# A change to a kernel

A Trainium2 kernel in raw Bass. Each change is traced through the code before it is run; then its result is given, and at the end why.

## The inputs

From the reference program:

~~~python
D_MODEL = 1024
BATCH = 1
SEQ = 512
DEPTH = 1
N_META = 16
EPS = 1e-6
ROPE_THETA = 10000.0
GLA_HEADS = 4
GLA_DK = 64
GLA_DV = 128
GLA_LOWRANK = 16
GLA_GATE_NORM = 16.0
GLA_CHUNK = 64
DSA_HEADS = 8
DSA_HD = 64
IDX_HEADS = 8
IDX_HD = 64
TOPK_MAX = 256
Q_BLOCK = 128
D_FF = 2816
GLA_WIDTH = GLA_HEADS * GLA_DV
DSA_WIDTH = DSA_HEADS * DSA_HD
MIX_WIDTH = GLA_WIDTH + DSA_WIDTH
IN_SIZES = (GLA_HEADS * GLA_DK, GLA_HEADS * GLA_DK, GLA_WIDTH, GLA_WIDTH, GLA_LOWRANK,
            DSA_WIDTH, DSA_WIDTH, DSA_WIDTH, IDX_HEADS * IDX_HD, IDX_HD, IDX_HEADS)
IN_COLS = sum(IN_SIZES)
kernel_name = "hymba_gla_dsa_macaron"
_drawn_inputs = setup_inputs
def setup_inputs(seed: int = 0) -> dict:
    key = jax.random.key(seed)
    ks = jax.random.split(key, 20)
    f32 = jnp.float32
    def w(k, shape, fan_in):
        return jax.random.normal(k, shape, f32) * (fan_in ** -0.5)
    def gain(k, shape):
        return 1.0 + 0.02 * jax.random.normal(k, shape, f32)
    return {
        "x": jax.random.normal(ks[0], (BATCH, SEQ, D_MODEL), f32),
        "meta_tokens": jax.random.normal(ks[1], (N_META, D_MODEL), f32),
        "ffn1_norm": gain(ks[2], (DEPTH, D_MODEL)),
        "ffn1_w_gate": w(ks[3], (DEPTH, D_MODEL, D_FF), D_MODEL),
        "ffn1_w_up": w(ks[4], (DEPTH, D_MODEL, D_FF), D_MODEL),
        "ffn1_w_down": w(ks[5], (DEPTH, D_FF, D_MODEL), D_FF),
        "mix_norm": gain(ks[6], (DEPTH, D_MODEL)),
        "w_in": w(ks[7], (DEPTH, D_MODEL, IN_COLS), D_MODEL),
        "gla_w_a2": w(ks[8], (DEPTH, GLA_LOWRANK, GLA_HEADS * GLA_DK), GLA_LOWRANK),
        "gla_b_a": 0.01 * jax.random.normal(ks[9], (DEPTH, GLA_HEADS * GLA_DK), f32),
        "gla_head_norm": gain(ks[10], (DEPTH, GLA_DV)),
        "w_out": w(ks[11], (DEPTH, MIX_WIDTH, D_MODEL), MIX_WIDTH),
        "ffn2_norm": gain(ks[12], (DEPTH, D_MODEL)),
        "ffn2_w_gate": w(ks[13], (DEPTH, D_MODEL, D_FF), D_MODEL),
        "ffn2_w_up": w(ks[14], (DEPTH, D_MODEL, D_FF), D_MODEL),
        "ffn2_w_down": w(ks[15], (DEPTH, D_FF, D_MODEL), D_FF),
        "final_norm": gain(ks[16], (D_MODEL,)),
    }
def setup_inputs(seed=0):
    import zlib
    import numpy as np
    out = dict(_drawn_inputs(seed))
    spreads = {}
    factors = {'ffn1_norm': 4.279,
     'mix_norm': 2.689,
     'gla_b_a': 8.0,
     'gla_head_norm': 6.431,
     'ffn2_norm': 7.825,
     'final_norm': 2.857}
    for name, (base, spread) in spreads.items():
        noise = np.random.default_rng([zlib.crc32(name.encode()), seed]).standard_normal(out[name].shape)
        drawn = base * np.exp(spread * noise) if base else spread * noise
        out[name] = __import__('jax').numpy.asarray(drawn.astype(out[name].dtype))
    for name, factor in factors.items():
        out[name] = (out[name] * factor).astype(out[name].dtype)
    return out
~~~

## The kernel

This version passes the check below. Parts that the changes do not touch are left out, as marked.

~~~python
import math
from contextlib import ExitStack
import concourse.bass as bass
from concourse import mybir
F32 = mybir.dt.float32
F32R = mybir.dt.float32r
U8 = mybir.dt.uint8
ALU = mybir.AluOpType
ACT = mybir.ActivationFunctionType
AX_X = mybir.AxisListType.X
P = 128
D = 1024
KT = D // P
META, SEQ = 16, 512
TOK = META + SEQ
HALF = TOK // 2
# ... lines 17 to 19 left out
GLA_HEADS, DK, DV = 4, 64, 128
HD = 64
HEADS = 8
TOPK = min(256, SEQ // 4)
# ... lines 24 to 29 left out
GROUPS = [(0, 8), (8, 8), (16, FT - 16)]
FFN_UNITS = 2 * FT + KT * len(GROUPS)
C_GQK, C_GV, C_GR, C_GA, C_DQK, C_DV, C_IQ, C_IK = 0, 512, 1024, 1536, 1552, 2576, 3088, 3600
N_GA, N_IKW, G_COL = 16, HD + HEADS, 96
M_IQ, M_IKW, M_GV, M_DQK, M_DV, M_GQK, M_GR, MIX_UNITS = 0, 4, 5, 9, 17, 21, 25, 29
N_DQK = 8
U_FFN1 = 0
U_MIX = U_FFN1 + FFN_UNITS
# ... lines 38 to 40 left out
BLK = [(0, TOPK)] + [(TOPK + 100 * i, 100) for i in range((TOK - TOPK) // 100)]
SEEN = [s + n for s, n in BLK]
MASK_AT = [sum(SEEN[:b]) for b in range(len(BLK))]
WIN = [(w, min(P, TOK - w)) for w in range(0, TOK, P)]
# ... lines 45 to 48 left out
RC_BLK = [4, 5, 6, 7, 8]
OUT_HALVES = [(4, 2), (4, 3), (4, 0), (4, 1), (0, 0), (0, 1), (0, 2), (0, 3)]
# ... lines 51 to 62 left out
def build(nc, x, meta, ffn1, ffn2, mix_norm, w_in, w_a2, b_a, head_norm, w_out, final_norm,
          cos_t, sin_t, out):
    ctx = ExitStack()
    with ctx:
        def sb(name, shape, dt=F32, scope=ctx):
            return scope.enter_context(nc.sbuf_tensor(name, shape, dt))
        def sem(name):
            return ctx.enter_context(nc.semaphore(name))
        ps = ctx.enter_context(nc.psum_tensor("ps", [P, 8, 512], F32))
# ... lines 72 to 81 left out
        ident = sb("ident", [P, P])
# ... lines 83 to 88 left out
        scrap = sb("scrap", [P, 1])
        n_orow = len(WIN) * GLA_HEADS
        pick = sb("pick", [P, 2 * n_orow - 1])
        ffn_scope = ExitStack()
        ah = sb("ah", [P, KT, TOK], F32R, ffn_scope)
        al = sb("al", [P, KT, TOK], F32R, ffn_scope)
        xin = sb("xin", [P, 5, D], F32, ffn_scope)
        ffn_scope.close()
        pja = sb("pja", [P, 8, TOK])
# ... lines 98 to 104 stand in the diff
        ikga = sb("ikga", [P, 2, TOK])
        ik, ga = ikga[:, 0, :], ikga[:, 1, :]
        gb = sb("gb", [P, 2, TOK])
        tri = sb("tri", [P, P])
        lvm = sb("lvm", [P, len(LEVELS), P], U8)
        S = t1[:, 0:GLA_HEADS * DV].rearrange("p (g n) -> p g n", g=GLA_HEADS)
        small = sb("small", [P, 112])
        rcol = small[:, 0:10]
        iwt = small[:, 16:48]
        orow = t0[0:len(WIN) * GLA_HEADS, 0:P]
        rout = small[:, 76:80]
        top8 = [small[:, 96:104], small[:, 104:112]]
        elast = small[:, 56:66]
        wa2 = sb("wa2", [N_GA, 2, P])
        iqs, iq_lo = ah, al[:, 0:4, :]
        index_scope = ExitStack()
        iks = sb("iks", [P, 2, TOK], F32R, index_scope)
        index_scope.close()
        gla_scope = ExitStack()
        xa = sb("xa", [P, 2, TOK], F32, gla_scope)
        xb = sb("xb", [P, 2, TOK], F32, gla_scope)
        gv = sb("gv", [P, 5, 512], F32, gla_scope)
        gla_scope.close()
# ... lines 128 to 137 stand in the diff
        oT = dv[:, :, :].rearrange("p c n -> p (c n)")[:, 0:4 * TOK].rearrange("p (a n) -> p a n", a=4)
        nba = small[:, 48:50]
        def at_win(w):
            width = WIN[w][1]
# ... lines 142 to 165 left out
        tok_turned, tok_kept, v_kept = sem("tok_turned"), sem("tok_kept"), sem("v_kept")
# ... lines 167 to 169 left out
        z_done, gate_neg, gate_abs, gate_exp, gate_ln, gate_g, gate_cum = (
            sem("z_done"), sem("gate_neg"), sem("gate_abs"), sem("gate_exp"), sem("gate_ln"), sem("gate_g"),
            sem("gate_cum"))
        zq_zero, picked = sem("zq_zero"), sem("picked")
        gqk_scaled, lv_diff, lv_exp, lv_x, lv_mm, at_done = (
            sem("gqk_scaled"), sem("lv_diff"), sem("lv_exp"), sem("lv_x"), sem("lv_mm"), sem("at_done"))
        kd_turned, kd_kept, s_mm, s_new, o_mm = (
            sem("kd_turned"), sem("kd_kept"), sem("s_mm"), sem("s_new"), sem("o_mm"))
        o_sq, o_sum, o_var, o_inv, o_rstd, gr_kept, gr_silu, o_spread, m_hi, m_lo = (
            sem("o_sq"), sem("o_sum"), sem("o_var"), sem("o_inv"), sem("o_rstd"), sem("gr_kept"),
# ... lines 180 to 187 stand in the diff
        g_hi, g_lo = sem("g_hi"), sem("g_lo")
        o_gated, o_normed, tri_done, nba_done = sem("o_gated"), sem("o_normed"), sem("tri_done"), sem("nba_done")
        at_act, h_early, out_even, sq2_done = sem("at_act"), sem("h_early"), sem("out_even"), sem("sq2_done")
# ... lines 191 to 203 left out
        def keep_x(eng, n):
            c, w = x_cols(n)
            eng.wait_ge(x_turned, n + 1)
            src = ps[:, n % 8, 0:4 * w].rearrange("p (k n) -> p k n", k=4)
            dst = h[:, 4 * (n % 2):4 * (n % 2) + 4, c:c + w]
            if n % 2 == 1:
                eng.activation(dst, src, ACT.Copy).then_inc(x_kept_act, 1)
            else:
                eng.tensor_copy(dst, src).then_inc(x_kept, 1)
        x_kept_act, sq0_done = sem("x_kept_act"), sem("sq0_done")
        def keep_y(eng, half):
            eng.wait_ge(rstd_done, 4)
            for t in range(4):
                eng.wait_ge(y_turned, 4 * half + t + 1)
                src, dst = ps[:, 4 * half + t, :], xin[:, t, 512 * half:512 * half + 512]
                if half:
                    eng.activation(dst, src, ACT.Copy, scale=rout[:, t:t + 1]).then_inc(y_kept_act, 1)
                else:
                    eng.tensor_scalar(dst, src, rout[:, t:t + 1], None, ALU.mult).then_inc(y_kept, 1)
# ... lines 223 to 254 left out
        def pe_mixer(pe, product, product_k, norm_product):
            for m in range(5):
# ... lines 257 to 260 left out
                rows = G_COL + N_GA if m == M_IKW else P
# ... lines 262 to 280 left out
            def out_mm(n, k, dd, c):
                k0, pair = OUT_HALVES[n]
# ... lines 283 to 338 left out
            for n, (b, hd) in enumerate(INDEX):
                q = index_pair(n)
                if n == 0:
                    pe.wait_ge(v_kept, 1)
# ... lines 343 to 347 left out
                else:
                    if n == 3:
                        pe.wait_ge(v_kept, 2)
                    pe.wait_ge(relu_done, n - 2)
                s, w = BLK[b]
                for a, (k0, kn) in enumerate(key_parts(b)):
                    kn = max(kn, 256)
# ... lines 355 to 376 left out
            for q in range(4):
                v_unit(M_DV, q, BLK)
            def fill_step(n):
                m, k = divmod(n, KT)
                u = U_MIX + FILL_UNITS[m]
                if k == 0:
                    pe.wait_ge(w_split, u + RING + 1)
                    if m == 0:
                        pe.wait_ge(v_kept, 4)
                    else:
                        fill_kept(pe, m - 1)
# ... lines 388 to 400 stand in the diff
                if t >= 2:
                    turn_free(pe, t - 2)
                for c in range(b + 1):
                    sc, wc = BLK[c]
# ... lines 405 to 429 stand in the diff
                    pe.wait_ge(w_split, u + RING + 1)
                for k in range(k0, k1):
                    mm = product_k(u % RING, 6, P, xh, xl, k, KT, k, 1)
                if k1 == KT:
                    mm.then_inc(w_used, 1)
            pe.wait_ge(q_roped, 8)
            pe.wait_ge(pj_kept, 5 + N_DQK)
# ... lines 437 to 461 stand in the diff
                for w in (2 * c, 2 * c + 1):
                    for t in range(2):
                        mm = pe.transpose(ps[:, c, (2 * (w % 2) + t) * P:(2 * (w % 2) + t + 1) * P],
                                          kdx[:, t, w * P:(w + 1) * P], ident[:, :])
                mm.then_inc(kd_turned, 1)
            n = 0
            for g in range(NLV):
# ... lines 469 to 471 left out
                else:
                    if g == 1:
                        gate_steps(2, 4, KT)
                        turn_kd(0)
                        turn_kd(1)
                    elif g == 2:
                        pe.wait_ge(gr_kept, 3)
                        gate_steps(3, 0, 4)
                    elif g == 3:
                        gate_steps(3, 4, KT)
# ... lines 482 to 484 left out
                        out_step(0, g - 4)
                    pe.wait_ge(lv_x, 3 * g)
                    if g == 2:
# ... lines 488 to 497 stand in the diff
                        s, width = WIN[w]
                        if g == 0:
                            for hd in range(GLA_HEADS):
# ... lines 501 to 511 left out
            pe.wait_ge(at_done, AT_DVE)
# ... lines 513 to 556 left out
            pe.wait_ge(o_gated, 2 * len(WIN))
# ... lines 558 to 580 left out
        def key_parts(b):
            n = SEEN[b]
            return [(0, n)] if n <= 512 else [(0, HALF), (HALF, n - HALF)]
        def key_view(ap, b):
            return ap if SEEN[b] <= 512 else halves(ap)
        def key_psum(b, w, bank):
            return ps[0:w, bank, 0:SEEN[b]] if SEEN[b] <= 512 else ps[0:w, bank:bank + 2, 0:HALF]
        o_square = [xb, gq]
        ATT_ORDER = [4, 3, 2, 1, 0]
        N_ATT = HEADS * len(BLK)
        def att_step(n):
# ... lines 592 to 598 stand in the diff
            if n_head % HEADS == 3 and n_head > HEADS:
                TURNS.append((False, n_head // HEADS - 1))
        TURNS.append((False, len(BLK) - 1))
        FILL_UNITS = [M_GQK, M_GQK + 1, M_GQK + 2, M_GQK + 3, M_GR, M_GR + 1]
        def fill_kept(eng, m):
            if m < 4:
                eng.wait_ge(gqk_scaled, m + 1)
            else:
                eng.wait_ge(gr_kept, m - 3)
        def by_dve(n):
            return n % 2 == 0
        def probs_kept(eng, n):
            eng.wait_ge(pt_dve if by_dve(n) else pt_act, n // 2 + 1)
        def turn_free(eng, t):
            is_head, n = TURNS[t]
# ... lines 614 to 620 stand in the diff
            eng.wait_ge(p_turned, n + 1)
            if n >= 3:
                eng.wait_ge(pv_done, n - 2)
            src, dst = ps[:, 4 + t % 2, 0:(b + 1) * w], pt[:, n % 3, 0:(b + 1) * w]
            if by_dve(n):
                eng.tensor_copy(dst, src).then_inc(pt_dve, 1)
            else:
                eng.activation(dst, src, ACT.Copy).then_inc(pt_act, 1)
# ... lines 629 to 635 stand in the diff
                act.activation(halves(dst), ps[0:rows, bank:bank + 2, 0:HALF], ACT.Copy).then_inc(pj_kept, 1)
            def keep_v(dst, m0, blocks, cols, first):
                act.wait_ge(w_used, U_MIX + m0 + 3 + RING + 1)
# ... lines 639 to 647 stand in the diff
                if m == 1:
                    root(1)
                if m < 4:
                    keep(2 * m, iq[:, m, :], P, U_MIX + m)
                elif m == 4:
                    keep(0, ik[0:HD, :], HD, U_MIX + m)
            for m in range(4):
                act.wait_ge(rope_done, m + 1)
                for e in range(2):
                    rows = slice(HD * e, HD * (e + 1))
                    act.activation(iqs[rows, 2 * m + e, :], iq[rows, m, :], ACT.Copy).then_inc(iq_his, 1)
            hi(U_MIX + M_GV + 2)
            act.wait_ge(rope_done, 5)
            act.activation(iks[0:HD, 0, :], ik[0:HD, :], ACT.Copy).then_inc(ik_his, 1)
# ... lines 662 to 674 left out
            for t in range(2):
                act.wait_ge(z_done, t + 1)
                z = ps[:, 4 + 2 * t:6 + 2 * t, 0:HALF]
                act.activation(halves(t01[:, t, :]), z, ACT.Relu, scale=-1.0, bias=nba[:, t:t + 1]).then_inc(gate_neg, 1)
                act.activation(halves(gb[:, t, :]), z, ACT.Abs, bias=ba[:, t:t + 1]).then_inc(gate_abs, 1)
            hi(u + 2)
            hi(u + 3)
            for r in range(N_DQK):
                if r >= 2:
                    hi(u + r + 2)
                keep(2 * (r % 4), pjb[:, r, :], P, u + r)
                if r == 1:
                    act.wait_ge(gate_abs, 2)
                    act.activation(gb[:, :, :], gb[:, :, :], ACT.Exp, scale=-1.0).then_inc(gate_exp, 1)
                if r == 2:
                    act.wait_ge(gate_exp, 1)
# ... lines 691 to 697 stand in the diff
            def probs(n):
# ... lines 699 to 729 stand in the diff
                    n = steps_before(g) + k
                    g4, c = GLA_HEADS * len(ws), ws[0] * GLA_HEADS * P
                    act.wait_ge(lv_mm, n + 1)
                    for m in range(P // (2 * b)):
                        rows = slice(2 * b * m, 2 * b * m + b)
                        src = ps[rows, lv_bank(n), 0:g4 * P // 2].rearrange("p (g m b) -> p g m b", g=g4, b=b)
                        dst = AT[rows, c:c + g4 * P].rearrange("p (g m a b) -> p g m a b", g=g4, a=2, b=b)
                        last = act.activation(dst[:, :, m, 1, :], src[:, :, m, :], ACT.Copy)
                    last.then_inc(at_act, 1)
            def kd_keep(c):
                act.wait_ge(kd_turned, c + 1)
                act.activation(kdt[:, 2 * c:2 * c + 2, :, :], ps[:, c, :].rearrange(
                    "p (w t n) -> p w t n", w=2, t=2), ACT.Copy).then_inc(kd_kept, 1)
# ... lines 743 to 745 left out
            for g in range(2, NLV):
# ... lines 747 to 749 left out
                if g == 5:
                    act.activation(qe, gb[:, :, :], ACT.Exp, scale=-1.0 / GATE_NORM).then_inc(qe_exp, 1)
                    act.activation(elast.rearrange("p (t w) -> p t w", t=2)[:, :, 0:FULL_WIN],
                                   gb[:, :, P - 1:FULL_WIN * P:P], ACT.Exp, scale=-1.0 / GATE_NORM).then_inc(el_exp, 1)
# ... lines 754 to 756 left out
            act.wait_ge(at_done, AT_DVE)
# ... lines 758 to 772 left out
            for hd in range(GLA_HEADS):
                act.wait_ge(o_normed, hd + 1)
                act.activation(ah[:, 4 + hd, META:TOK], oT[:, hd, META:TOK], ACT.Copy).then_inc(g_hi, 1)
            hi(U_OUT + 7)
            for d in range(KT):
# ... lines 778 to 782 left out
                act.activation(t01[:, d % 2, META:TOK], h[:, d, META:TOK], ACT.Square).then_inc(sq2_done, 1)
        def dve_mixer(dve, prep, prep_lo):
            dve.wait_ge(rstd_done, 2)
            dve.wait_ge(mix_loaded, 48)
            dve.tensor_tensor(cosr, cosr, rstd[:, :], ALU.mult).then_inc(tables_done, 1)
            dve.tensor_tensor(sinr, sinr, rstd[:, :], ALU.mult).then_inc(tables_done, 1)
# ... lines 789 to 817 left out
            for hd in range(HEADS):
                m, e = divmod(hd, 2)
                rows = slice(HD * e, HD * (e + 1))
                dve.wait_ge(iq_his, hd + 1)
                dve.tensor_tensor(iq_lo[rows, m, :], iq[rows, m, :], iqs[rows, hd, :].bitcast(F32),
                                  ALU.subtract).then_inc(iq_los, 1)
            dve.wait_ge(w_used, U_MIX + M_GV + 3 + RING + 1)
            for b in range(2, len(WIN)):
                n = WIN[b][1]
                dve.tensor_scalar(gv[0:n, b, :], ps[0:n, V_BANKS[M_GV][b], :], rcol[0:n, RC_WIN[b]:RC_WIN[b] + 1], None,
                                  ALU.mult).then_inc(v_kept_dve, 1)
            for n, (b, hd) in enumerate(INDEX):
# ... lines 830 to 834 left out
                if hd == 0:
                    dve.tensor_scalar(sc, r, weight, None, ALU.mult).then_inc(acc_done, 1)
                else:
                    dve.wait_ge(acc_done, n - 1)
                    dve.scalar_tensor_tensor(out=sc, in0=r, scalar=weight, in1=sc, op0=ALU.mult,
                                             op1=ALU.add).then_inc(acc_done, 1)
            dve.wait_ge(acc_done, 32)
            for b in range(len(BLK)):
# ... lines 843 to 846 left out
                else:
                    dve.tensor_tensor(own, own, tri[0:w, 0:w], ALU.add).then_inc(tri_done, 1)
# ... lines 849 to 865 left out
            def select_end(pair):
                for c, top, sc in blocks(pair):
                    dve.wait_ge(top_taken, 2 * (pair + 1) * rounds + c + 1)
                    dve.tensor_scalar(sc, sc, TAKEN * 0.5, NEG, ALU.is_gt, ALU.mult).then_inc(mask_done, 1)
            for pair in range(2):
                with dve.Fori(0, rounds // 4) as i:
                    for j in range(4):
                        select(pair, j, i)
                select_end(pair)
            dve.wait_ge(mask_done, 5)
            dve.wait_ge(lv_step, 5 * len(LEVELS))
            def masked(n):
                b, hd, s, w = att_step(n)
# ... lines 879 to 900 stand in the diff
                dst = pja[:, 4 + m, :] if m < 4 else gr[(m - 4) // 2][:, m % 2, :]
                dve.wait_ge(w_used, U_MIX + unit + RING + 1)
                dve.scalar_tensor_tensor(out=halves(dst), in0=ps[:, bank:bank + 2, 0:HALF],
                                         scalar=DK ** -0.5 if m < 2 else 1.0, in1=halves(rstd[:, :]), op0=ALU.mult,
                                         op1=ALU.mult).then_inc(gqk_scaled if m < 4 else gr_kept, 1)
            def gate_work(n):
                if n == 1:
                    dve.wait_ge(gate_ln, 1)
                    dve.wait_ge(gate_neg, 2)
                    dve.tensor_tensor(t01[:, :, :], t01[:, :, :], gb[:, :, :], ALU.add).then_inc(gate_g, 1)
                elif 2 <= n < 2 + 2 * len(WIN):
                    t, (s, w) = (n - 2) // len(WIN), WIN[(n - 2) % len(WIN)]
                    dve.wait_ge(gate_g, 1)
                    dve.tensor_tensor_scan(gb[:, t, s:s + w], ones[:, 0:w], t01[:, t, s:s + w], 0.0, ALU.mult,
                                           ALU.add).then_inc(gate_cum, 1)
                elif 12 <= n < 16:
                    e, z = n % 2, zq[(n - 12) // 2]
                    dve.wait_ge(gate_cum, 2 * len(WIN))
                    dve.memset(z[64 * (1 - e):64 * (1 - e) + DK, :, e, :], 0.0).then_inc(zq_zero, 1)
                elif n == 25:
                    for t in range(2):
                        b3 = gb[:, t, 0:FULL_WIN * P].rearrange("p (w n) -> p w n", n=P)
                        x3 = kdx[:, t, :].rearrange("p (w n) -> p w n", n=P)
                        dve.tensor_tensor(x3, b3[:, :, P - 1:P].broadcast_to([P, FULL_WIN, P]), b3,
                                          ALU.subtract).then_inc(kd_diff, 1)
                elif n == 28:
                    dve.wait_ge(kd_exp, 1)
                    dve.wait_ge(gqk_scaled, 4)
                    for t in range(2):
                        dve.tensor_tensor(kdx[:, t, :], kdx[:, t, :], gk[:, t, 0:FULL_WIN * P],
                                          ALU.mult).then_inc(kd_ready, 1)
            def level_diff(g):
                if g >= 3:
                    dve.wait_ge(lv_mm, steps_before(g - 1))
                b5, x5 = lv_ap(gb, g), lv_ap(xbuf[g % 2], g)
                s = LEVELS[g - 1]
                ref = b5[:, :, :, 0, s - 1:s].broadcast_to([P, 2, b5.shape[2], s])
# ... lines 938 to 966 stand in the diff
                x5, k5, q5 = lv_ap(xbuf[g % 2], g), lv_ap(gk, g), lv_ap(gq, g)
                m, b = x5.shape[2], LEVELS[g - 1]
                for e in range(2):
                    rows = slice(64 * e, 64 * e + DK)
                    z = zq[g % 2][rows, :, e, 0:m * b].rearrange("p t (m b) -> p t m b", b=b)
                    dve.tensor_tensor(z, x5[rows, :, :, 1, :], q5[rows, :, :, 1, :], ALU.mult).then_inc(lv_x, 1)
                dve.tensor_tensor(x5[:, :, :, 0, :], x5[:, :, :, 0, :], k5[:, :, :, 0, :], ALU.mult).then_inc(lv_x, 1)
            def level_take(g):
                for k, ws in enumerate(lv_steps(g)):
# ... lines 976 to 979 left out
                    if g == 0:
                        src = ps[0:width, bank:bank + 2, 0:2 * width].rearrange("p e (t n) -> p t e n", t=2)
                        sel = ident[0:width, 0:width].unsqueeze(1).unsqueeze(1).broadcast_to([width, 2, 2, width])
                        dve.tensor_tensor(at_win(w), src, sel, ALU.mult).then_inc(at_done, 1)
                    else:
                        b, g4 = LEVELS[g - 1], GLA_HEADS * len(ws)
                        dve.wait_ge(at_done, n)
                        src = ps[0:width, bank, 0:g4 * width // 2].rearrange("p (g m b) -> p g m b", g=g4, b=b)
# ... lines 988 to 991 left out
                        dve.copy_predicated(dst[:, :, :, 1, :], sel, src).then_inc(at_done, 1)
            level_take(0)
            for g in range(1, NLV):
# ... lines 995 to 1001 left out
                if g == 5:
                    dve.wait_ge(qe_exp, 1)
                    dve.tensor_tensor(qe, qe, gq, ALU.mult).then_inc(qe_ready, 1)
# ... lines 1005 to 1008 left out
            def add_early(d):
                dve.wait_ge(w_used, U_OUT + (d - 4) // 2 + RING + 1)
                part = h[:, d, META:TOK]
                dve.tensor_tensor(part, ps[:, EARLY_BANK[d], :], part, ALU.add).then_inc(h_early, 1)
# ... lines 1013 to 1082 left out
        def _(sp):
# ... lines 1084 to 1100 left out
            def ffn_loads(weights, u0):
                _, w_gate, w_up, w_down = weights
# ... lines 1103 to 1183 left out
        def _(pool):
            pool.sem_inc(w_split, RING)
            pool.memset(ident[:, :], 0.0).then_inc(c_zero, 1)
# ... lines 1187 to 1193 left out
            def lo(u, i=None):
                slot = u % RING
                pool.wait_ge(w_hi, at(i, RING, u + 1))
                pool.tensor_tensor(wl[:, slot, :], raw[:, slot, :], wh[:, slot, :].bitcast(F32),
                                   ALU.subtract).then_inc(w_split, 1)
# ... lines 1199 to 1211 left out
            for n, s in enumerate(LEVELS):
# ... lines 1213 to 1230 left out
                                   channel_multiplier=-1).then_inc(lv_step, 1)
                steps += 1
                pool.wait_ge(lv_step, steps)
                pool.tensor_copy(lvm[:, n, :], scratch).then_inc(lv_step, 1)
# ... lines 1235 to 1241 stand in the diff
            for n in range(8):
                lo(U_MIX + M_DQK + 3 + n)
                pool.wait_ge(swapped[5 + n], 64)
                s = sw[:, n % 4, :]
                pool.tensor_tensor(s, s, sinr, ALU.mult).then_inc(q_sin, 1)
                pool.tensor_tensor(pjb[:, n, :], pjb[:, n, :], cosr, ALU.mult).then_inc(q_cos, 1)
                pool.wait_ge(q_sin, n + 1)
                pool.wait_ge(q_cos, n + 1)
                pool.tensor_tensor(pjb[:, n, :], pjb[:, n, :], s, ALU.add).then_inc(q_roped, 1)
            lo(U_MIX + M_DV + 3)
# ... lines 1252 to 1261 left out
        def _(act):
            def hi(u, i=None):
                slot = u % RING
                if u == U_MIX + M_IKW:
                    act.wait_ge(ikw_loaded, 16)
                if i is None and u >= U_END:
                    return
                act.wait_ge(w_in_slot[slot], at(i, 16, 16 * (u // RING + 1)))
                act.wait_ge(w_used, at(i, RING, u + 1))
                act.activation(wh[:, slot, :], raw[:, slot, :], ACT.Copy).then_inc(w_hi, 1)
            def prep_hi(norm, d, h_count):
                act.wait_ge(h_done, h_count + 1)
                tk = tokens_of(norm)
                act.activation(xh[:, d, tk], h[:, d, tk], ACT.Copy, scale=gains[:, norm, d:d + 1]).then_inc(x_hi, 1)
# ... lines 1276 to 1279 left out
            def ffn(u0, number, norm):
# ... lines 1281 to 1284 left out
                for f0, cnt in GROUPS:
# ... lines 1286 to 1293 left out
                    first = 1 if f0 == 0 else 0
# ... lines 1295 to 1303 left out
                    last = f0 == GROUPS[-1][0]
                    for d in range(KT):
# ... lines 1306 to 1308 left out
                        elif last:
                            act.wait_ge(sq_done, 3 * KT + d + 1)
                            act.activation(h[:, d, tk], h[:, d, tk], ACT.Copy,
                                           scale=gains[:, 3, d:d + 1]).then_inc(y_done, 1)
# ... lines 1313 to 1336 left out
        def _(dve):
# ... lines 1338 to 1370 left out
            def ffn(u0, number, norm):
# ... lines 1372 to 1376 left out
                for f0, cnt in GROUPS:
# ... lines 1378 to 1398 left out
                    last = f0 == GROUPS[-1][0]
# ... lines 1400 to 1442 left out
        def _(pe):
# ... lines 1444 to 1465 left out
            def ffn(u0, number, norm):
# ... lines 1467 to 1470 left out
                for f0, cnt in GROUPS:
# ... lines 1472 to 1486 left out
                    first = 1 if f0 == 0 else 0
# ... lines 1488 to 1569 left out
~~~

## The check

Each version is built for the chip and then run in the instruction-level simulator with its race detector on. The run must end, and the outputs must be finite and agree with the reference within bounds. A version can fail by a data race, a semaphore race, a deadlock, NaN or inf, wrong values, a read of memory that it has not written, or a refusal by the build. The simulator fills memory that was never written with NaN and refuses most reads of bytes that still belong to an earlier tile.

## Change 1, to the kernel above

~~~diff
--- before.py
+++ after.py
@@ -98,7 +98,7 @@
         iq = sb("iq", [P, 4, TOK])
         sw = sb("sw", [P, 4, TOK])
         pjb = sb("pjb", [P, 8, TOK])
-        dv = sb("dv", [P, 5, HEADS * (HD + 1)])
+        dv = sb("dv", [P, 5, HEADS * HD])
         mask = sb("mask", [P, sum(SEEN)])
         cs = sb("cs", [P, 2, TOK])
         cosr, sinr = cs[:, 0, :], cs[:, 1, :]
@@ -128,10 +128,10 @@
         lg = sb("lg", [P, 4, TOK])
         sw_flat = sw[:, :, :].rearrange("p a n -> p (a n)")
         pt = sw_flat[:, 0:3 * 512].rearrange("p (a n) -> p a n", a=3)
-        onat = sw_flat[:, 3 * 512:3 * 512 + HEADS * HD]
-        dv_heads = dv[:, :, :].rearrange("p c (h d) -> p c h d", d=HD + 1)
+        ospread = sw_flat[:, 3 * 512:3 * 512 + 512]
         stat = small[:, 66:76]
-        rinv = small[:, 80:88]
+        psum_of = [small[:, 16:24], small[:, 24:32]]
+        rinv = [small[:, 32:40], small[:, 40:48]]
         gq, gk = pja[:, 4:6, :], pja[:, 6:8, :]
         gr = [cs[:, :, :], pjb[:, 6:8, :]]
         AT = pjb[:, 0:4, :].rearrange("p a n -> p (a n)")
@@ -180,8 +180,8 @@
             sem("gr_silu"), sem("o_spread"), sem("m_hi"), sem("m_lo"))
         qk_done, lg_done, exp_done = sem("qk_done"), sem("lg_done"), sem("exp_done")
         p_turned, pt_dve, pt_act = sem("p_turned"), sem("pt_dve"), sem("pt_act")
-        pv_done, sum_inv, o_scaled, n_turned = sem("pv_done"), sem("sum_inv"), sem("o_scaled"), sem("n_turned")
-        dv_ones = sem("dv_ones")
+        pv_done, sum_inv, o_scaled = sem("pv_done"), sem("sum_inv"), sem("o_scaled")
+        r_spread, r_kept, tail_done, tail_min = sem("r_spread"), sem("r_kept"), sem("tail_done"), sem("tail_min")
         kd_ready, qe_ready, kd_diff, kd_exp, qe_exp, el_exp, s_zero = (
             sem("kd_ready"), sem("qe_ready"), sem("kd_diff"), sem("kd_exp"), sem("qe_exp"), sem("el_exp"),
             sem("s_zero"))
@@ -388,13 +388,21 @@
                 mm = product_k(u % RING, 0, P, xh, xl, k, KT, k, 1)
                 if k == KT - 1:
                     mm.then_inc(w_used, 1)
-            def logits(n):
-                b, hd, s, w = att_step(n)
-                pair, e = hd // 2, HD * (hd % 2)
-                for a, (k0, kn) in enumerate(key_parts(b)):
-                    mm = pe.matmul(ps[0:w, qk_bank(n) + a, 0:kn], pjb[e:e + HD, pair, s:s + w],
-                                   pjb[e:e + HD, 4 + pair, k0:k0 + kn], start=True, stop=True)
-                mm.then_inc(qk_done, 1)
+            def logits(p):
+                for n in (2 * p, 2 * p + 1):
+                    b, hd, s, w = att_step(n)
+                    pair, e = hd // 2, HD * (hd % 2)
+                    pe.matmul(ps[0:w, qk_bank(n), 0:main_keys(b)], pjb[e:e + HD, pair, s:s + w],
+                              pjb[e:e + HD, 4 + pair, 0:main_keys(b)], start=True, stop=True).then_inc(qk_done, 1)
+            def tails(e):
+                b, _, s, w = att_step(0)
+                if e == 0:
+                    pe.wait_ge(v_kept, 6)
+                for hd in range(e, HEADS, 2):
+                    rows = slice(HD * e, HD * (e + 1))
+                    mm = pe.matmul(ps[0:w, TAIL_BANK, tail_cols(hd)], pjb[rows, hd // 2, s:s + w],
+                                   pjb[rows, 4 + hd // 2, 512:TOK], start=True, stop=True)
+                mm.then_inc(tail_done, 1)
             def turn_probs(n, t):
                 b, hd, s, w = att_step(n)
                 pe.wait_ge(exp_done, n + 1)
@@ -405,25 +413,36 @@
                     mm = pe.transpose(ps[0:wc, 4 + t % 2, c * w:(c + 1) * w], lg[0:w, n % 4, sc:sc + wc],
                                       ident[0:w, 0:w])
                 mm.then_inc(p_turned, 1)
-            def values(n):
+            def values(p):
+                n = 2 * p
                 b, hd, s, w = att_step(n)
+                i = n // HEADS
+                if n == 0:
+                    pe.wait_ge(v_kept, 7)
+                if hd == 0 and i == 1:
+                    pe.wait_ge(lg_done, HEADS)
+                if hd == 0 and i >= 2:
+                    pe.wait_ge(o_scaled, i - 1)
                 probs_kept(pe, n)
-                if hd == 0 and n:
-                    pe.wait_ge(o_scaled, n // HEADS)
-                c0 = (hd % 4) * (HD + 1)
+                probs_kept(pe, n + 1)
+                o = ps[:, pv_bank(i), (hd // 2) * w:(hd // 2 + 1) * w]
                 for c in range(b + 1):
                     wc = BLK[c][1]
-                    mm = pe.matmul(ps[0:w, 2 + hd // 4, c0:c0 + HD + 1], pt[0:wc, n % 3, c * w:(c + 1) * w],
-                                   dv_heads[0:wc, c, hd, :], start=(c == 0), stop=(c == b))
-                mm.then_inc(pv_done, 1)
-            def turn_out(i, t):
+                    for e in range(2):
+                        mm = pe.matmul(o[HD * e:HD * (e + 1), :], dv[0:wc, c, (hd + e) * HD:(hd + e + 1) * HD],
+                                       pt[0:wc, (n + e) % 3, c * w:(c + 1) * w], start=(c == 0), stop=(c == b))
+                        if c == b:
+                            mm.then_inc(pv_done, 1)
+            def spread_sums(i, t):
                 s, w = BLK[ATT_ORDER[i]]
-                pe.wait_ge(o_scaled, i + 1)
+                pe.wait_ge(sum_inv, i + 1)
                 turn_free(pe, t - 2)
-                for j in range(4):
-                    mm = pe.transpose(ps[:, 4 + t % 2, j * w:(j + 1) * w], onat[0:w, j * P:(j + 1) * P],
-                                      ident[0:w, 0:w])
-                mm.then_inc(n_turned, 1)
+                for hd in range(HEADS):
+                    e, j = HD * (hd % 2), hd // 2
+                    mm = pe.matmul(ps[e:e + HD, 4 + t % 2, j * w:(j + 1) * w],
+                                   rinv[i % 2][0:w, hd:hd + 1].broadcast_to([w, HD]), ident[0:w, 0:w],
+                                   start=True, stop=True)
+                mm.then_inc(r_spread, 1)
             def gate_steps(m, k0, k1):
                 u = U_MIX + M_GR + m
                 if k0 == 0:
@@ -437,25 +456,25 @@
             logits(0)
             for k in range(KT):
                 fill_step(k)
-            for t, (is_head, n) in enumerate(TURNS):
-                if not is_head:
-                    if n == len(BLK) - 1:
-                        pe.wait_ge(lg_done, N_ATT)
-                        gate_steps(2, 0, 2)
-                        values(N_ATT - 1)
-                        gate_steps(2, 2, 4)
-                    turn_out(n, t)
-                    continue
-                if n + 1 < N_ATT:
-                    pe.wait_ge(lg_done, n + 1 if n + 1 <= HEADS else n)
-                    logits(n + 1)
-                if n == 0:
-                    pe.wait_ge(v_kept, 7)
-                    pe.wait_ge(dv_ones, 1)
-                else:
-                    values(n - 1)
-                fill_step(KT + n)
-                turn_probs(n, t)
+                if k in (2, 3):
+                    tails(k - 2)
+            for p in range(PAIRS):
+                if p + 1 < PAIRS:
+                    pe.wait_ge(lg_done, 2 * p + 2)
+                    logits(p + 1)
+                fill_step(KT + 2 * p)
+                if p:
+                    values(p - 1)
+                fill_step(KT + 2 * p + 1)
+                for n in (2 * p, 2 * p + 1):
+                    turn_probs(n, TURNS.index((True, n)))
+                if p % 4 == 1 and p > 4:
+                    spread_sums(p // 4 - 1, TURNS.index((False, p // 4 - 1)))
+            pe.wait_ge(lg_done, N_ATT)
+            gate_steps(2, 0, 2)
+            values(PAIRS - 1)
+            spread_sums(len(BLK) - 1, len(TURNS) - 1)
+            gate_steps(2, 2, 4)
             def turn_kd(c):
                 pe.wait_ge(kd_ready, 2)
                 pe.wait_ge(at_done, 3)
@@ -488,10 +507,12 @@
                         pe.wait_ge(kd_kept, 2)
                     pe.wait_ge(at_done, steps_before(max(g - 1, 1)))
                 for k, ws in enumerate(lv_steps(g)):
-                    if g == 0 and k == 1:
-                        pe.wait_ge(m_lo, len(BLK))
+                    if g == 0 and k == 0:
+                        fill_kept(pe, 5)
+                    elif g == 0 and k == 1:
+                        pe.wait_ge(r_kept, len(BLK))
                     elif g == 0 and k == 2:
-                        fill_kept(pe, 5)
+                        pe.wait_ge(o_scaled, len(BLK))
                     elif g == 0 and k >= 3:
                         pe.wait_ge(at_done, k - 2)
                     for w in ws:
@@ -592,7 +613,15 @@
             b = ATT_ORDER[n // HEADS]
             return (b, n % HEADS) + BLK[b]
         def qk_bank(n):
-            return 6 if n < HEADS else 6 + n % 2
+            return 6 + n % 2
+        def main_keys(b):
+            return min(SEEN[b], 512)
+        PAIRS = N_ATT // 2
+        TAIL_BANK, TAIL = 3, TOK - 512
+        def tail_cols(n):
+            return slice(TAIL * n, TAIL * (n + 1))
+        def pv_bank(i):
+            return 2 + i % 2
         TURNS = []
         for n_head in range(N_ATT):
             TURNS.append((True, n_head))
@@ -614,7 +643,7 @@
             if is_head:
                 probs_kept(eng, n)
             else:
-                eng.wait_ge(m_lo, n + 1)
+                eng.wait_ge(r_kept, n + 1)
         def keep_probs(eng, n):
             b, hd, s, w = att_step(n)
             t = TURNS.index((True, n))
@@ -629,7 +658,7 @@
         def lv_bank(n):
             g = STEPS[n][0]
             k = n - steps_before(g)
-            return (2, 4, 0)[k % 3] if g == 0 else (2, 3, 4)[k] if g % 2 else (0, 1, 5)[k]
+            return (0, 4, 2)[k % 3] if g == 0 else (2, 3, 4)[k] if g % 2 else (0, 1, 5)[k]
         def act_mixer(act, hi, prep_hi, root):
             def keep(bank, dst, rows, u, i=None):
                 act.wait_ge(w_used, at(i, 4, u + RING + 1))
@@ -639,9 +668,6 @@
                 act.wait_ge(tok_kept, 4)
                 for b, (s, n) in enumerate(blocks[0:first]):
                     src, to = ps[0:n, V_BANKS[m0][b], :], dst[0:n, b]
-                    if m0 == M_DV:
-                        src = src.rearrange("p (h d) -> p h d", d=HD)
-                        to = to[:, :, 0:HD]
                     act.activation(to, src, ACT.Copy, scale=rcol[0:n, cols[b]:cols[b] + 1]).then_inc(v_kept, 1)
             for m in range(5):
                 hi(U_MIX + m + 2)
@@ -691,7 +717,7 @@
                     act.activation(gb[:, :, :], gb[:, :, :], ACT.Ln, bias=1.0).then_inc(gate_ln, 1)
             for q in range(4):
                 hi(U_MIX + M_DV + q + 2)
-            keep_v(dv_heads, M_DV, BLK, RC_BLK, 5)
+            keep_v(dv[:, :, :], M_DV, BLK, RC_BLK, 5)
             hi(U_MIX + M_GQK + 2)
             hi(U_MIX + M_GQK + 3)
             act.activation(scrap[:, :], scrap[:, :], ACT.Exp).then_inc(scrap_done, 1)
@@ -699,31 +725,46 @@
                 b, hd, s, w = att_step(n)
                 row = lg[0:w, n % 4, 0:SEEN[b]]
                 act.wait_ge(lg_done, n + 1)
-                act.activation(row, row, ACT.Exp, scale=-1.0, bias=stat[0:w, n % 4:n % 4 + 1]).then_inc(exp_done, 1)
+                i = n // HEADS
+                if n % HEADS == 0 and i >= 2:
+                    act.wait_ge(sum_inv, i - 1)
+                act.activation(row, row, ACT.Exp, scale=-1.0, bias=stat[0:w, n % 4:n % 4 + 1],
+                               accum_out=psum_of[i % 2][0:w, n % HEADS:n % HEADS + 1]).then_inc(exp_done, 1)
+            def keep_spread(i):
+                w = BLK[ATT_ORDER[i]][1]
+                t = TURNS.index((False, i))
+                act.wait_ge(r_spread, i + 1)
+                if i:
+                    act.wait_ge(m_lo, i)
+                act.activation(ospread[:, 0:4 * w], ps[:, 4 + t % 2, 0:4 * w], ACT.Copy).then_inc(r_kept, 1)
+            def out_hi(i):
+                s, w = BLK[ATT_ORDER[i]]
+                act.wait_ge(o_scaled, i + 1)
+                act.activation(ah[:, 0:4, s:s + w], ospread[:, 0:4 * w].rearrange("p (j n) -> p j n", j=4),
+                               ACT.Copy).then_inc(m_hi, 1)
             def level_exp(g):
                 act.wait_ge(lv_diff, 2 * g)
                 part = xbuf[g % 2][:, :, 0:TOK if TOK % (2 * LEVELS[g - 1]) == 0 else FULL_WIN * P]
                 act.activation(part, part, ACT.Exp, scale=-1.0 / GATE_NORM).then_inc(lv_exp, 1)
             probs(0)
-            for is_head, n in TURNS:
-                if is_head:
-                    if n + 1 < N_ATT:
-                        probs(n + 1)
-                    if not by_dve(n):
-                        keep_probs(act, n)
-                    if n % KT == 1:
-                        hi(U_MIX + M_GR + n // KT)
+            probs(1)
+            for p in range(PAIRS):
+                for n in (2 * p, 2 * p + 1):
+                    if n + 2 < N_ATT:
+                        probs(n + 2)
                     if n == 26:
                         act.wait_ge(kd_diff, 2)
                         act.activation(kdx, kdx, ACT.Exp, scale=-1.0 / GATE_NORM).then_inc(kd_exp, 1)
-                else:
-                    if n == len(BLK) - 1:
-                        level_exp(1)
-                    s, w = BLK[ATT_ORDER[n]]
-                    t = TURNS.index((False, n))
-                    act.wait_ge(n_turned, n + 1)
-                    act.activation(ah[:, 0:4, s:s + w], ps[:, 4 + t % 2, 0:4 * w].rearrange(
-                        "p (j n) -> p j n", j=4), ACT.Copy).then_inc(m_hi, 1)
+                keep_probs(act, 2 * p + 1)
+                if p > 4 and p % 4 == 2:
+                    out_hi(p // 4 - 1)
+                if p > 4 and p % 4 == 1:
+                    keep_spread(p // 4 - 1)
+                if p % 4 == 0:
+                    hi(U_MIX + M_GR + p // 4)
+            keep_spread(len(BLK) - 1)
+            out_hi(len(BLK) - 1)
+            level_exp(1)
             def level_take(g):
                 b = LEVELS[g - 1]
                 for k, ws in enumerate(lv_steps(g)):
@@ -879,22 +920,37 @@
                 dve.wait_ge(qk_done, n + 1)
                 if n >= 4:
                     dve.wait_ge(p_turned, n - 3)
-                src = ps[0:w, qk_bank(n), 0:SEEN[b]] if SEEN[b] <= 512 else ps[0:w, qk_bank(n):qk_bank(n) + 2, 0:HALF]
-                dve.tensor_tensor_reduce(out=key_view(lg[0:w, n % 4, 0:SEEN[b]], b), in0=src,
-                                         in1=key_view(mask[0:w, MASK_AT[b]:MASK_AT[b] + SEEN[b]], b), scale=-HD ** -0.5,
-                                         scalar=3.0e38, op0=ALU.add, op1=ALU.min,
+                m = main_keys(b)
+                first = 3.0e38
+                if m < SEEN[b]:
+                    first = stat[0:w, 4 + n % 4:5 + n % 4]
+                    dve.wait_ge(tail_done, 1 + hd % 2)
+                    dve.tensor_tensor_reduce(out=lg[0:w, n % 4, m:SEEN[b]], in0=ps[0:w, TAIL_BANK, tail_cols(hd)],
+                                             in1=mask[0:w, MASK_AT[b] + m:MASK_AT[b] + SEEN[b]], scale=-HD ** -0.5,
+                                             scalar=3.0e38, op0=ALU.add, op1=ALU.min,
+                                             accum_out=first).then_inc(tail_min, 1)
+                    dve.wait_ge(tail_min, n + 1)
+                dve.tensor_tensor_reduce(out=lg[0:w, n % 4, 0:m], in0=ps[0:w, qk_bank(n), 0:m],
+                                         in1=mask[0:w, MASK_AT[b]:MASK_AT[b] + m], scale=-HD ** -0.5,
+                                         scalar=first, op0=ALU.add, op1=ALU.min,
                                          accum_out=stat[0:w, n % 4:n % 4 + 1]).then_inc(lg_done, 1)
+            def invert_sums(i):
+                w = BLK[ATT_ORDER[i]][1]
+                dve.wait_ge(exp_done, HEADS * (i + 1))
+                if i >= 2:
+                    dve.wait_ge(r_spread, i - 1)
+                dve.reciprocal(rinv[i % 2][0:w, :], psum_of[i % 2][0:w, :]).then_inc(sum_inv, 1)
             def scale_out(i):
+                w = BLK[ATT_ORDER[i]][1]
+                dve.wait_ge(pv_done, HEADS * (i + 1))
+                dve.wait_ge(r_kept, i + 1)
+                dve.tensor_tensor(ospread[:, 0:4 * w], ps[:, pv_bank(i), 0:4 * w], ospread[:, 0:4 * w],
+                                  ALU.mult).then_inc(o_scaled, 1)
+            def out_lo(i):
                 s, w = BLK[ATT_ORDER[i]]
-                o = ps[0:w, 2:4, 0:4 * (HD + 1)].rearrange("p a (h d) -> p a h d", d=HD + 1)
-                r = rinv[0:w, :].rearrange("p (a h) -> p a h", a=2)
-                dve.wait_ge(pv_done, HEADS * (i + 1))
-                dve.reciprocal(r.unsqueeze(3), o[:, :, :, HD:HD + 1]).then_inc(sum_inv, 1)
-                if i:
-                    dve.wait_ge(n_turned, i)
-                dve.wait_ge(sum_inv, i + 1)
-                dve.tensor_tensor(onat[0:w, :].rearrange("p (a h d) -> p a h d", a=2, d=HD), o[:, :, :, 0:HD],
-                                  r.unsqueeze(3).broadcast_to([w, 2, 4, HD]), ALU.mult).then_inc(o_scaled, 1)
+                dve.wait_ge(m_hi, i + 1)
+                dve.tensor_tensor(al[:, 0:4, s:s + w], ospread[:, 0:4 * w].rearrange("p (j n) -> p j n", j=4),
+                                  ah[:, 0:4, s:s + w].bitcast(F32), ALU.subtract).then_inc(m_lo, 1)
             def keep_fill(m):
                 unit = M_GQK + m
                 bank = 6 if m > 5 else 0
@@ -938,29 +994,30 @@
                 dve.tensor_tensor(x5[:, :, :, 0, :], ref, b5[:, :, :, 0, :], ALU.subtract).then_inc(lv_diff, 1)
                 dve.tensor_tensor(x5[:, :, :, 1, :], b5[:, :, :, 1, :], ref, ALU.subtract).then_inc(lv_diff, 1)
             masked(0)
-            for is_head, n in TURNS:
-                if is_head:
-                    if n % KT == 0:
-                        keep_fill(n // KT)
-                    if n + 1 < N_ATT:
-                        masked(n + 1)
-                    gate_work(n)
-                    if n % HEADS == 0 and n:
-                        scale_out(n // HEADS - 1)
-                    if by_dve(n):
-                        keep_probs(dve, n)
-                else:
-                    if n == len(BLK) - 1:
-                        keep_fill(5)
-                        dve.wait_ge(p_turned, N_ATT)
-                        dve.wait_ge(gate_cum, 2 * len(WIN))
-                        level_diff(1)
-                        scale_out(n)
-                    s, w = BLK[ATT_ORDER[n]]
-                    t = TURNS.index((False, n))
-                    dve.wait_ge(m_hi, n + 1)
-                    dve.tensor_tensor(al[:, 0:4, s:s + w], ps[:, 4 + t % 2, 0:4 * w].rearrange(
-                        "p (j n) -> p j n", j=4), ah[:, 0:4, s:s + w].bitcast(F32), ALU.subtract).then_inc(m_lo, 1)
+            masked(1)
+            for p in range(PAIRS):
+                if p % 4 == 0:
+                    keep_fill(p // 4)
+                for n in (2 * p, 2 * p + 1):
+                    if n + 2 < N_ATT:
+                        masked(n + 2)
+                if p > 3 and p % 4 == 0:
+                    invert_sums(p // 4 - 1)
+                gate_work(2 * p)
+                gate_work(2 * p + 1)
+                keep_probs(dve, 2 * p)
+                if p > 4 and p % 4 == 2:
+                    scale_out(p // 4 - 1)
+                if p > 4 and p % 4 == 3:
+                    out_lo(p // 4 - 1)
+            last = len(BLK) - 1
+            invert_sums(last)
+            keep_fill(5)
+            dve.wait_ge(p_turned, N_ATT)
+            dve.wait_ge(gate_cum, 2 * len(WIN))
+            level_diff(1)
+            scale_out(last)
+            out_lo(last)
             dve.wait_ge(gqk_scaled, 4)
             def level_x(g):
                 dve.wait_ge(lv_exp, g)
@@ -1235,7 +1292,6 @@
                 steps += 1
             run(1 + len(LEVELS), U_MIX + 6 - 1 - len(LEVELS))
             pool.wait_ge(h_done, H_OUT)
-            pool.memset(dv_heads[:, :, :, HD:HD + 1], 1.0).then_inc(dv_ones, 1)
             run(U_MIX + 6, M_DQK - 6)
             for n in range(3):
                 lo(U_MIX + M_DQK + n)
~~~

### Trace

1. The diff, in order.
 - `dv` loses its ones column: 5×520 becomes 5×512 floats.
 - `onat` becomes `ospread` at the same place in `sw`. `psum_of` and `rinv` take `small` 16:48.
 - `n_turned` and `dv_ones` go. `r_spread`, `r_kept`, `tail_done` and `tail_min` come.
 - PE: `logits` by pairs, `tails` in bank 3, `values` transposed into banks 2/3, `spread_sums` in banks 4/5, and a new loop over `PAIRS`.
 - PE level 0: the waits at k = 0, 1, 2 change.
 - Helpers: `qk_bank`, `main_keys`, `pv_bank`, `turn_free` now on `r_kept`, and `lv_bank` for g == 0 from (2,4,0) to (0,4,2).
 - ACT: `keep_v`, `probs` with an accumulator, `keep_spread`, `out_hi`, new loop.
 - DVE: `masked` in two parts, `invert_sums`, `scale_out`, `out_lo`, new loop.
 - Pool: the ones memset goes.

2. Sizes. TOK = 528, BLK = (0,128),(128,100),(228,100),(328,100),(428,100), SEEN = 128..528, N_ATT = 40, PAIRS = 20, TAIL = 16. `oT` needs 4·528 = 2112 floats of `dv`, which now has 2560. Later buffers move 160 bytes down together, so the overlays after `dv` keep their relation.

3. Does `psum_of`/`rinv` overwrite live `iwt` (16:48)? The index loop on DVE reads the weights. `probs(0)` waits `lg_done` 1, which DVE raises after that loop and after `mask_done` 5. The first `rinv` write is later still on DVE. Not live.

4. Reuse by parity. `probs` at n = 16 (i = 2) waits `sum_inv` 1, so `psum_of[0]` has been inverted. `invert_sums(2)` waits `r_spread` 1, so `rinv[0]` has been read. For `ospread`, `keep_spread(i)` waits `m_lo` i, which is `out_lo(i-1)`. All three are closed.

5. TURNS: (False,0) is t = 12, then 21, 30, 39 and 44. PE at p = 5 turns heads 10 and 11 (t = 10, 11), then `spread_sums(0)` at t = 12, bank 4, with `turn_free(10)`. Head 13 (t = 14, p = 6) waits `r_kept` 1, which ACT raises at p = 5. The order matches.

6. Could the pair loops deadlock?
 - Trip p = 0: PE waits `lg_done` 2, and DVE has `masked(0)`, `masked(1)` ahead of its loop. `tails` are issued before the loop and need only `v_kept`.
 - Trip p = 9: `logits(10)` waits `lg_done` 20, given by DVE at p = 8. `masked(20)` waits `qk_done` 21 and `p_turned` 17. `values(8)` (heads 16, 17) waits `o_scaled` 1, from DVE p = 6. ACT `keep_probs(19)` waits `pv_done` 17, given by `values(8)` before the turn of head 19.
 - Trip p = 19: `out_lo(3)` gives `m_lo` 4, which `keep_spread(4)` awaits after the loop. `invert_sums(4)` waits `exp_done` 40, and PE then spreads at t = 44.
 No cycle appears.

7. `pt` slots: three for pairs. Head n+3 overwrites slot n%3 after `pv_done` ≥ n+1, and `values` increments once per head in head order. That holds.

8. Values. `o[64e:64e+64]` at column (hd//2)·w gives partition 64e+d and pair j, the layout the old transposes produced. `start=True` clears only the quadrants written, and the two halves lie in different quadrants. The spread matmul of a broadcast `rinv` column with `ident` yields rinv[n] on 64 rows. The arithmetic agrees.

9. Bank 3 between tails and values: `values` at i = 1 waits `lg_done` 8, so all eight tails have been read. However, `masked(0)` waits only `tail_done` 1 and may read bank 3, columns 0:16, while `tails(1)` writes columns 16:32 of the same bank and quadrants. The Trainium skill's PSUM page says such accesses must be guarded by bank × quadrant, not by address. The bytes are disjoint, and DVE is probably late from its selection loop, but no printed line orders the pair. A possible bank conflict stands here.

10. A pointer scalar in `tensor_tensor_reduce` (`scalar=first`): the producer is awaited through `tail_min` n+1. The Trainium skill does not say what this builder accepts there.

11. Level 0 with the new banks. The level-0 take reads one window `w` per step, so there are five steps, each over `bank:bank+2`: k = 0 in 0/1, k = 1 in 4/5, k = 2 in 2/3, k = 3 in 0/1, k = 4 in 4/5. Entering waits: k = 0 `gr_kept` 2 (banks 0/1 emptied by `keep_fill(5)`); k = 1 `r_kept` 5 (bank 4; bank 5 through `values(19)`'s waits); k = 2 `o_scaled` 5; k = 3 `at_done` 1; k = 4 `at_done` 2. Each entry is covered.

12. Who writes banks 0 and 1 next? At g == 1 PE runs `gate_steps(2, 4, KT)` (bank 6, and no wait since k0 ≠ 0), then `turn_kd(0)` and `turn_kd(1)`. These transpose into `ps[:, c, ...]`, all 512 columns of banks 0 and 1. Their waits are `kd_ready` 2 and the unchanged `pe.wait_ge(at_done, 3)`.
 Under the old (2,4,0), banks 0/1 belonged only to k = 2, whose take raises `at_done` to 3, so 3 was exact. Under (0,4,2) the last user is k = 3, whose take raises `at_done` to 4.

13. Is `at_done` 4 implied some other way? PE's last waits in level 0 are at values 1 and 2. `kd_ready` is raised at `gate_work(28)`, long before. The wait `at_done` ≥ steps_before(1) = 5 stands after the `turn_kd` calls. Lines 469 to 471 lie ahead of the `else:` that holds these calls, so they belong to the g = 0 arm or the loop head, before any g = 0 matmul in that trip. Nothing printed orders DVE's read for window 3 (banks 0 and 1, columns 0:256) before the transposes overwrite those columns.

14. Consequence: with `at_done` = 3, DVE may be reading `ps[0:128, 0:2, 0:256]` for window 3 while PE writes bank 0. The four gate product steps may separate them in time, but they are no ordering. The bytes themselves overlap.

15. Ranking. The stale `at_done` 3 is missing on every schedule and covers the same bytes; the tails/DVE bank sharing in step 9 is earlier but at disjoint columns. Both are unordered accesses. The forecast is a data race report, most likely `turn_kd` against the level-0 take of window 3. Wrong values would follow only if the accesses really collided or came in the wrong order.

Verdict before the run: it fails with a data race (chance of passing: 8 in 100).

### Result

The version failed with a data race.

~~~text
PsumBankConflict: PSUM bank conflict (core 0): PE WRITE(ps) and the earlier PE WRITE(ps) both use PSUM bank 3, partitions 0-31, and nothing orders them: the earlier instruction is PE instruction #4199 and engine PE is only synchronized with PE instructions through #4175. PSUM collision: two Tensor Engine matmuls from different row tiles (stationary operands at SBUF partitions 0 and 64, tiling mode 64x128) write the same PSUM bank quadrant (partitions 0-99 and 0-99) without ordering. The PE array runs different row tiles of one tiling mode concurrently; on trn2 this is NRT error 1004 (PSUM_COLLISION) at 4 or more fp32 columns per matmul and silently wrong sums at 1-2 columns.
Prior Instruction I-6482 :  PE Matmult out=[dt.float32@ps_set+1632:[[4096, 100], [1, 16]]] in=[dt.float32@pjb_set+4208:[[4224, 64], [1, 16]], dt.float32@pjb_set+2012:[[4224, 64], [1, 100]]] start_tensor_calc=True stop_tensor_calc=True tile_size=(64, 128) tile_position=(0, 0)  update:S[tail_done]++1
Current Instruction I-6489 :  PE Matmult out=[dt.float32@ps_set+1552:[[4096, 100], [1, 16]]] in=[dt.float32@pjb_set+272960:[[4224, 64], [1, 16]], dt.float32@pjb_set+270764:[[4224, 64], [1, 100]]] start_tensor_calc=True stop_tensor_calc=True tile_size=(64, 128) tile_position=(64, 0) 
~~~

## Trying a fix

The message names two PE writes to `ps` bank 3. The prior one, I-6482, ends at element 1632, which is 3·512 + 96: the columns of `tail_cols(6)`, with operands at partition 0, so it is the last matmul of `tails(0)` and raises `tail_done`. The current one, I-6489, at 1552 is `tail_cols(1)` with operands at partition 64, the first of `tails(1)`. Both are 64x128 row tiles over output partitions 0-99. The change's `tails(e)` waits only when `e == 0`, and queue order does not separate row tiles. A repair can make PE await `tail_done` 1 before the odd heads; one bank leaves no room for moving them. The same missing bank order stands in `masked`, which reads after `tail_done` 1 (step 9), and in `turn_kd`, whose `at_done` 3 precedes the take of window 3 (steps 12 to 14). Both counts are raised too.

~~~diff
--- before.py
+++ after.py
@@ -399,4 +399,6 @@
                 if e == 0:
                     pe.wait_ge(v_kept, 6)
+                else:
+                    pe.wait_ge(tail_done, 1)
                 for hd in range(e, HEADS, 2):
                     rows = slice(HD * e, HD * (e + 1))
@@ -478,5 +480,5 @@
             def turn_kd(c):
                 pe.wait_ge(kd_ready, 2)
-                pe.wait_ge(at_done, 3)
+                pe.wait_ge(at_done, 4)
                 for w in (2 * c, 2 * c + 1):
                     for t in range(2):
@@ -925,5 +927,5 @@
                 if m < SEEN[b]:
                     first = stat[0:w, 4 + n % 4:5 + n % 4]
-                    dve.wait_ge(tail_done, 1 + hd % 2)
+                    dve.wait_ge(tail_done, 2)
                     dve.tensor_tensor_reduce(out=lg[0:w, n % 4, m:SEEN[b]], in0=ps[0:w, TAIL_BANK, tail_cols(hd)],
                                              in1=mask[0:w, MASK_AT[b] + m:MASK_AT[b] + SEEN[b]], scale=-HD ** -0.5,
~~~

PE now starts `tails(1)` only after the last even matmul has completed, DVE reads bank 3 after both sets, and `turn_kd` follows the window 3 take. None of the three waits depends on work that it holds back: `tails` precede the pair loop, and level 0 gives `at_done` 5 without `turn_kd`. The remaining risk is a fault later in the rewritten loops, which the first stop hid: the pointer scalar, the accumulator sums or a left-out overlay. A pass is more likely than not. Chance of passing: 72 in 100.

The patched version passed the check.

The run confirms that the order between the two row tiles, with the two raised counts, lets the check pass; the patched version was not run on a chip. One sentence of the try is wrong: I-6482 starts at element 1632 and does not end there; it writes 16 columns from it. The patch cures the fault and keeps the change. The odd tails may no longer start before the even ones have completed, nor DVE's first tail read before `tails(1)` has. The `masked` and `turn_kd` hunks were not run alone, so neither is proven needed. The printed lines show no other place to mend.

## Why change 1 failed

The deciding rule is in the Trainium skill's PSUM page: TensorE writes from different row tiles of one tiling mode to one bank × quadrant need synchronisation, which queue order does not give. Before the change, `logits(n + 1)` waited `lg_done` for the first eight heads, which share a bank; later heads alternate banks with the row tile.

Whether a chip would be harmed is unclear: 16 columns is within the range that raises error 1004, but the fill products, in a left-out helper and likely using the full array, run between the two.

The trace in hindsight. The class was reached by a wrong cause. Step 15 is false where it says "most likely `turn_kd` against the level-0 take of window 3": the run stopped at two PE matmuls of `tails`. Step 9 came nearest, but paired `tails(1)` with DVE's read and never set it against `tails(0)`.

The `at_done` 3 fault of steps 12 to 14 was not reached, because the simulator stopped earlier. By the printed waits it looks real, though step 13 partly rests on left-out lines; the patched version has 4. Step 9's overlap with DVE was not reached either, and the patched version waits `tail_done` 2. Its pass also shows that the scalar operand of step 10 is accepted by the build and the simulator.

To carry over. When a change packs matmuls from different row tiles of one tiling mode (here operands at partitions 0 and 64) into one PSUM bank and a common quadrant of output partitions, check that PE waits, directly or through another engine, or by an explicit drain, for the first row tile's completion before it issues the second, even when their columns are disjoint.
